# A change to a kernel

A Trainium2 kernel in Tile. Each change is traced through the code before it is run; then its result is given, and at the end why.

## The inputs

From the reference program:

~~~python
D_MODEL = 1024
BATCH = 1
SEQ = 256
DEPTH = 2
BLOCK_Q = 128
EPS = 1e-6
NEG = -1e30
D_FF = 2816
MLA_HEADS = 8
MLA_Q_RANK = 256
MLA_KV_RANK = 128
MLA_NOPE = 64
MLA_ROPE = 32
MLA_V = 64
ROPE_THETA = 10000.0
SWA_HEADS = 8
SWA_KV_HEADS = 2
SWA_HD = 64
SWA_WINDOW = 128
NSA_HEADS = 8
NSA_KV_HEADS = 2
NSA_HD = 64
NSA_CMP_LEN = 32
NSA_CMP_STRIDE = 16
NSA_CMP_HIDDEN = 128
NSA_SEL_LEN = 64
NSA_TOPK = 16
NSA_WINDOW = 512
NSA_FORCE = 1e4
DIFF_HEADS = 4
DIFF_HD = 64
N_BUCKETS = 32
MAX_DIST = 128
N_BIAS_HEADS = SWA_HEADS + NSA_HEADS + DIFF_HEADS
N_BRANCH = 4
BRANCH_W = 512
IN_COLS = sum(COL_SIZES)
N_MIXERS = 2
N_ATTN_LAYERS = (DEPTH + 1) // 2
N_RET_LAYERS = DEPTH // 2
NORM_EPS = 1e-6
N_NORMS = 6
DILATED_GROUPS = ((128, 1), (512, 4), (2048, 16))
N_GROUPS = len(DILATED_GROUPS)
H_A = 16
DH_A = 64
D_A = H_A * DH_A
ATTN_IN_COLS = N_GROUPS * 3 * D_A
BLK = 64
NEG_INF = -1e30
NUM_BUCKETS = 32
REL_MAX_DISTANCE = 1024
H_R = 4
DK_R = D_MODEL // H_R
D_V = H_R * DV_R
def setup_inputs(seed=0):
    out = dict(first_inputs(seed))
    for name, value in second_inputs(seed + 1).items():
        if name != "x":
            out[name + "_2"] = value
    return out
def setup_inputs(seed=0):
    import zlib
    import numpy as np
    out = dict(_drawn_inputs(seed))
    spreads = {}
    factors = {'mla_q_norm': 5.474, 'swa_sinks': 3.882}
    for name, (base, spread) in spreads.items():
        noise = np.random.default_rng([zlib.crc32(name.encode()), seed]).standard_normal(out[name].shape)
        drawn = base * np.exp(spread * noise) if base else spread * noise
        out[name] = jnp.asarray(drawn.astype(out[name].dtype))
    for name, factor in factors.items():
        out[name] = (out[name] * factor).astype(out[name].dtype)
    return out
~~~

## The kernel

This version passes the check below. Parts that the changes do not touch are left out, as marked.

~~~python
import math
from collections import deque
from contextlib import ExitStack
from itertools import islice
import numpy as np
import concourse.bass as bass
import concourse.bacc as bacc
import concourse.tile as tile
from concourse import mybir
from concourse.bass_utils import run_bass_kernel_spmd
FT = mybir.dt.float32
FR = mybir.dt.float32r
BF = mybir.dt.bfloat16
AF = mybir.ActivationFunctionType
OP = mybir.AluOpType
AX = mybir.AxisListType
S, D, DFF = 256, 1024, 2816
P = 128
KC = D // P
KF = DFF // P
# ... lines 21 to 61 left out
    for c0, rel, ok in ((0, off, np.abs(off) <= 64), (512, 2 * d, (d % 2 == 0) & (np.abs(d) < 128)),
                        (768, 2 * d, (d % 8 == 0) & (np.abs(d) < 128))):
# ... lines 64 to 83 left out
class Weave:
    def __init__(self):
        self.main, self.aux = deque(), deque()
    def add(self, *gens):
        self.main.extend(gens)
# ... lines 89 to 95 left out
    def fill(self, ns=math.inf):
        self.step(self.aux)
        while ns > 0 and (n := self.step(self.main)) is not None:
# ... lines 99 to 101 left out
            self.step(self.main)
    def drain(self):
        self.fill()
        while self.step(self.aux) is not None:
            pass
# ... lines 107 to 112 stand in the diff
        self.const = pool("const", bufs=1)
        self.ring = pool("ring", bufs=3)
        self.act = pool("act", bufs=1)
        self.nrm = pool("nrm", bufs=2)
        self.psum = pool("psum", bufs=8, space=bass.MemoryType.PSUM)
        self.dram = pool("dram", bufs=1, space=bass.MemoryType.DRAM)
        nc = self.nc
        self.ident = self.const.tile([P, P], FT, name="ident")
        nc.sync.dma_start(self.ident, a["c_ident"])
        self.mhalf = self.const.tile([P, 8], FT, name="mhalf")
        nc.gpsimd.memset(self.mhalf, -0.5)
        self.h = [self.act.tile([P, D], FT, name=f"h{t}") for t in range(2)]
# ... lines 125 to 129 left out
    def bank(self, tag):
        return self.psum.tile([P, 512], FT, tag=tag, name="bank", bufs={"a": 3, "s": 3, "o": 2}[tag])
    def unit(self, parts, n, fix=None, moves=None, place=None):
        nc = self.nc
        w = self.ring.tile([P, 2048], FT, tag="w", name="w")
        hi, lo = (place(x) if place else self.ring.tile([P, 2048], FR, tag=x, name=x) for x in ("hi", "lo"))
        for dst, src in parts(w):
# ... lines 137 to 142 left out
        for dst, src in moves:
            nc.scalar.activation(dst(hi), src(w), AF.Copy)
            nc.vector.tensor_sub(dst(lo), src(w), dst(hi).bitcast(FT))
        return hi, lo
    def unit_kc(self, src, k, c, place=None, cuts=1):
        n = k // cuts
        hi, lo = self.unit(lambda w: [(w[:, i * c:(i + n) * c].rearrange("p (k c) -> p k c", k=n), src[:, i:i + n])
                                      for i in range(0, k, n)], k * c, place=place)
        v = lambda t: t[:, :k * c].rearrange("p (k c) -> p k c", k=k)
        return v(hi), v(lo)
    def mm3(self, out, s, m, start, stop):
        (sh, sl), (mh, ml) = s, m
        self.mm(out, sh, mh, start, False)
        self.mm(out, sh, ml, False, False)
        self.mm(out, sl, mh, False, stop)
    def mm(self, out, s, m, start=True, stop=True):
        i = self.nc.tensor.matmul(out, s, m, start=start, stop=stop)
        name = out.tensor.name
        if start and name in self.last:
            self.tc.add_manual_dep(i.ins, self.last[name], NOSYNC)
        self.last[name] = self.newest = i.ins.name
    def split(self, dst, sl, src):
        hi, lo = dst
# ... lines 166 to 172 stand in the diff
        nc = self.nc
        r = self.nrm.tile([P, 1], FT, tag=tag, name="rstd", bufs=4)
        nc.vector.scalar_tensor_tensor(r, ss[:, 0:1], EPS, ss[:, 1:2], op0=OP.add, op1=OP.add)
        nc.gpsimd.tensor_tensor(r, r, self.mhalf[:, 0:1], op=OP.pow)
        return r
    def pow_rstd(self, x):
        self.nc.vector.tensor_scalar(x, x, EPS, None, op0=OP.add)
        self.nc.gpsimd.tensor_tensor(x, x, self.mhalf[:, :x.shape[1]], op=OP.pow)
    def meansq(self, x, acc, n, scale=1.0):
        junk = self.nrm.tile([P, 512], BF, tag="junk", name="junk", bufs=1)
        self.nc.scalar.activation(junk[:, :x.shape[1]], x, AF.Square, scale=scale / math.sqrt(n), accum_out=acc)
    def ss_tile(self, tag):
        return self.nrm.tile([P, 2], FT, tag=tag, name="ss", bufs=4)
    def half(self, c):
        return slice(512 * c, 512 * c + 512)
    def h_stats(self, t, c):
        if c == 0:
            self.ss[t] = self.ss_tile("ssh")
        self.meansq(self.h[t][:, self.half(c)], self.ss[t][:, c:c + 1], D)
    def xT_tiles(self):
        hi = self.act.tile([P, KC, S], FR, tag="xhi", name="xhi")
        lo = self.act.tile([P, KC, S], FR, tag="xlo", name="xlo")
        return hi, lo
    def norm_T(self, t, g, xT):
        nc = self.nc
        r = self.rstd(self.ss[t])
        U = []
# ... lines 200 to 206 left out
    def to_T(self, u, xT, k0, t, behind=None):
        nc = self.nc
        n = u.shape[1] // P
        ps = self.bank("s")
        for j in range(n):
            i = nc.tensor.transpose(ps[:, P * j:P * j + P], u[:, P * j:P * j + P], self.ident)
            if behind:
                self.tc.add_manual_dep(i.ins, behind, NOSYNC)
        self.split(xT, (slice(None), slice(k0, k0 + n), slice(t * P, t * P + P)),
                   ps[:, :P * n].rearrange("p (k c) -> p k c", k=n))
    def swiglu_p(self, G, U, n):
        nc = self.nc
        th = self.ffn.tile([P, 512], FT, tag="th", name="th")
# ... lines 220 to 224 left out
    def ffn_phase(self, x_gain, wg, wu, wd, finish, ahead, meanwhile=None, first=False):
        tc, nc = self.tc, self.nc
        with tc.tile_pool(name="ffn", bufs=2) as self.ffn:
            place = lambda x: self.ffn.tile([P, 2048], FR, tag="unit" + x, name=x, bufs=2)
            xT, self.xT = self.xT, None
            if xT is None:
                xT = self.xT_tiles()
# ... lines 232 to 235 left out
            pT = (self.ffn.tile([P, KF, S], FR, tag="pThi", name="pThi", bufs=1),
                  self.ffn.tile([P, KF, S], FR, tag="pTlo", name="pTlo", bufs=1))
# ... lines 238 to 272 left out
    def rows_out(self, yT, nk, src, finish, last=4, tags="os", place=None, even=False):
# ... lines 274 to 278 left out
        for k in range(0, nk - last, 2):
            u = self.unit_kc(src(k, 2), 2, D)
# ... lines 281 to 285 left out
        U = [self.unit_kc(src(k, 2), 2, D, place if place and k >= nk - (2 if even else 4) else None) for k in range(nk - last, nk, 2)]
        ks = range(nk - last, nk)
        order = [(0, c, k) for k in ks for c in range(2)] if even else [(0, c, k) for c in range(2) for k in ks]
        order += [(1, c, k) for k in ks[:-2] for c in range(2)] + [(1, c, k) for c in range(2) for k in ks[-2:]]
        for i, (t, c, k) in enumerate(order):
            mul(U[(k - ks[0]) // 2], k % 2, k, t, c)
            if k == nk - 1:
# ... lines 293 to 295 left out
    def add_scaled(self, scale):
        def finish(t, c, acc):
            h = self.h[t][:, self.half(c)]
            self.nc.vector.scalar_tensor_tensor(h, acc, scale, h, op0=OP.mult, op1=OP.add)
            self.h_stats(t, c)
# ... lines 301 to 307 stand in the diff
            h = self.h[t][:, self.half(c)]
            nc.vector.scalar_tensor_tensor(h, acc, scale, h, op0=OP.mult, op1=OP.add)
            self.h_stats(t, c)
            v = V[c] = self.ffn.tile([P, 512], FT, tag="th", name="v")
            nc.vector.tensor_mul(v, h, fg[:, self.half(c)])
            if c == 0:
                S2[t] = self.ss_tile("ssf")
            self.meansq(v, S2[t][:, c:c + 1], D)
# ... lines 316 to 318 left out
            r2 = self.nrm.tile([P, 1], FT, tag="rstdf", name="r2", bufs=4)
            nc.vector.tensor_add(s2[:, 0:1], s2[:, 0:1], s2[:, 1:2])
            nc.vector.scalar_tensor_tensor(r2, s2[:, 0:1], r, r, op0=OP.mult, op1=OP.mult)
            self.pow_rstd(r2)
            nc.vector.tensor_mul(r2, r2, r)
            for c in range(2):
                u = self.nrm.tile([P, 512], FT, tag="u", name="u", bufs=2)
                nc.vector.scalar_tensor_tensor(u, V[c], r2, g[:, self.half(c)], op0=OP.mult, op1=OP.mult)
                self.to_T(u, xT, 4 * c, t)
                nc.scalar.activation(self.h[t][:, self.half(c)], V[c], AF.Copy, scale=r)
        return finish
    def add_normed(self, g, scale, weight, store=False):
        st = {}
# ... lines 332 to 380 left out
    def bias1(self):
# ... lines 382 to 392 left out
        self.mm(b[:20, :384], tab, oh)
# ... lines 394 to 402 left out
    def bcast(self, src, n, name, tag=None, pool=None):
        t = (pool or self.mx).tile([P, n], FT, tag=tag or name, name=name)
        self.nc.sync.dma_start(t, bass.AP(tensor=src.tensor, offset=src.offset, ap=[[0, P], [1, n]]))
        return t
    def stats(self):
        return tuple(self.mx.tile([P, 2, 8], FT, tag=x, name=x, bufs=3) for x in ("m", "den"))
    def softmax1(self, q, k, T, st, h, sink=None):
        nc = self.nc
        m, den = st
# ... lines 412 to 418 stand in the diff
            nc.scalar.activation(e[:, c], e[:, c], AF.Exp, bias=m[:, t, h:h + 1], scale=-1.0,
                                 accum_out=den[:, t, h:h + 1])
        return e
    def flip1(self, e):
# ... lines 423 to 442 stand in the diff
        w = y.shape[1] // n
# ... lines 444 to 450 stand in the diff
        rec = self.mx.tile([P, 2, 8], FT, tag="rec", name="rec", bufs=2)
        self.nc.vector.reciprocal(rec, den)
        for t in range(2):
            y = self.y_tile()
            self.scaled_heads(y, O[t], rec[:, t])
            self.to_T(y, yT, 0, t)
    def project(self, w, c, xT, b, j, k0=0, nk=KC, first=True, last=True):
        o = b[:, 256 * j:256 * j + 256]
        for k in range(nk):
            self.mm3(o, (w[0][:, k, c], w[1][:, k, c]), (xT[0][:, k0 + k], xT[1][:, k0 + k]),
                     first and k == 0, last and k == nk - 1)
    def tok_lead(self, units, width, xT, t):
        b = self.bank("a")
        ts = slice(t * P, t * P + P)
        for i, u in enumerate(units):
            for k in range(4):
                self.mm3(b[:, :width], (xT[0][:, 4 * i + k, ts], xT[1][:, 4 * i + k, ts]),
                         (u[0][:, k, :width], u[1][:, k, :width]), i == 0 and k == 0, i == 1 and k == 3)
        return b
    def unit4(self, parts, c, fix=None):
        v = lambda t: t[:, :4 * c].rearrange("p (k c) -> p k c", k=4)
        hi, lo = self.unit(lambda w: parts(v(w)), 4 * c, None if fix is None else lambda w: fix(v(w)))
        return v(hi), v(lo)
    def mix1(self, l):
        tc, nc, a, weave = self.tc, self.nc, self.a, self.weave
        with tc.tile_pool(name="mix", bufs=1) as self.mx:
            mx = self.mx
            win = a["w_in"][l]
            xT = self.xT_tiles()
            g = self.gain(a["norm_g"][l, 1])
            for t in range(2):
                self.norm_T(t, g, xT)
# ... lines 483 to 497 stand in the diff
                    parts = lambda w: [(w.rearrange("p (k g c) -> p k g c", k=8, g=2)[:, :, g],
                                        cols(c0 + 256 * g + 128 * i, c0 + 256 * g + 128 * i + 128)) for g in range(2)]
                    move = lambda j: (lambda x: x.rearrange("p (j k g c) -> p j k g c", j=2, k=8, g=2)[:, j],
                                      lambda x: x.rearrange("p (k g j c) -> p j k g c", j=2, k=8, g=2)[:, j])
                    u = tuple(x.rearrange("p (j k c) -> p j k c", j=2, k=8)
                              for x in self.unit(parts, 2048, None, [move(0), move(1)]))
                    b = self.bank("a")
                    for j in range(2):
                        for k in range(KC):
                            self.mm3(b[:, 256 * j:256 * j + 256], tuple(x[:, j, k] for x in u),
                                     (xT[0][:, k], xT[1][:, k]), k == 0, k == KC - 1)
                        yield 2600
                    nc.scalar.activation(qT[:, 2 * i:2 * i + 2], b.rearrange("p (j c) -> p j c", j=2), AF.Copy,
                                         scale=-0.125)
            def keys(name, srcs):
                n = len(srcs)
                wv = lambda w: w[:, :1024 * n].rearrange("p (k g c) -> p k g c", k=8, g=n)
                u = self.unit(lambda w: [(wv(w)[:, :, i], cols(c, c + 128)) for i, c in enumerate(srcs)], 1024 * n)
                b = self.bank("a")
                for j in range(n):
                    for k in range(KC):
                        self.mm3(b[:, 256 * j:256 * j + 256], tuple(wv(x)[:, k, j] for x in u),
                                 (xT[0][:, k], xT[1][:, k]), k == 0, k == KC - 1)
                    yield 2600
                x = R[name] = mx.tile([P, n, S], FT, tag=name, name=name)
                nc.vector.tensor_copy(x, b[:, :256 * n].rearrange("p (j c) -> p j c", j=n))
            def mla_in():
# ... lines 525 to 527 left out
                U = [self.unit4(lambda w, i=i: [(w[:, :, 0:416], rows(i, 0, 416))], 448, swap) for i in range(2)]
# ... lines 529 to 531 left out
                cT = R["cT"] = tuple(mx.tile([P, 3, S], FR, tag="cT" + s, name="cT" + s) for s in ("hi", "lo"))
                B = []
                for t in range(2):
# ... lines 535 to 537 left out
                    parts = ((0, 256), (256, 128))
# ... lines 539 to 554 left out
                krt = mx.tile([P, 1, S], FT, tag="krt", name="krt")
# ... lines 556 to 560 left out
                x = mx.tile([P, 2, S], FT, tag="rot", name="rot")
# ... lines 562 to 564 left out
            def mla_up():
                cT, kT = R["cT"], R["kT"]
                def uq_parts(w):
                    wv = w.rearrange("p (k h c) -> p k h c", k=2, h=8)
                    src = a["mla_w_uq"][l].rearrange("(k p) (h c) -> p k h c", p=P, h=8)
# ... lines 570 to 607 left out
            def diff_in():
                dqk = R["dqk"] = mx.tile([P, 2, 4, S], FT, tag="q8", name="dqk")
                for i in range(4):
                    u = self.unit_kc(cols(2488 + 256 * i, 2744 + 256 * i), KC, 256)
                    b = self.bank("a")
                    for j in range(2):
                        self.project(u, slice(128 * j, 128 * j + 128), xT, b, j)
                        yield 2600
                    nc.scalar.activation(dqk[:, i // 2, 2 * (i % 2):2 * (i % 2) + 2],
                                         b.rearrange("p (j c) -> p j c", j=2), AF.Copy, scale=-0.125 if i < 2 else 1.0)
            merged = mx.tile([P, KC, S], FT, name="merged")
            TH = {}
            def gate(i, cs=range(0, D, 256)):
                wg = a["w_gate"][l, i]
                for c in cs:
                    u = self.unit_kc(wg[:, c:c + 256].rearrange("(k p) c -> p k c", p=P), KC, 256)
                    b = self.bank("a")
                    for j in range(2):
                        self.project(u, slice(P * j, P * j + P), xT, b, j)
                        yield 2600
                    th = TH[i, c] = mx.tile([P, 512], FT, tag="th", name="th", bufs=4)
# ... lines 629 to 640 stand in the diff
                        self.project(u, slice(c0, c0 + P), yT, b, j, 0, 4)
                    ms = merged[:, c // P:c // P + 2]
                    mf = ms.rearrange("p k c -> p (k c)")
                    if i == first:
                        nc.vector.scalar_tensor_tensor(mf, th, 1.0, b, op0=OP.add, op1=OP.mult)
                    else:
                        nc.vector.scalar_tensor_tensor(th, th, 1.0, b, op0=OP.add, op1=OP.mult)
                        nc.vector.tensor_add(mf, mf, th)
                    if mT is not None:
                        self.split(mT, (slice(None), slice(c // P, c // P + 2)), ms)
                    yield 2600
            first = 1
# ... lines 653 to 663 stand in the diff
            tiles = {}
            def bias(h):
                if h not in tiles:
# ... lines 667 to 695 stand in the diff
            T = self.bias1_tile(20, 1)
            qT, kT, v = R["qT"], R["kT"], R["v"]
            def mla(h):
                hs = slice(64 * h, 64 * h + 64)
                return (lambda: self.softmax1(qT[0:96, h], kT[0:96, h], T[:, 0], st_a, h),
                        self.flip1, lambda e: self.pv1(e, (v[0][:, hs], v[1][:, hs]), O_a, hs))
            self.attend([mla(h) for h in range(8)], 3600)
            weave.drain()
            yT = self.yT_tiles()
# ... lines 705 to 739 stand in the diff
            lp = self.bcast(a["diff_lambda"][l], 256, "lp", "cg").rearrange("p (i d) -> p i d", i=4)
            lam = mx.tile([P, 4], FT, name="lam")
            for i in range(2):
                nc.vector.tensor_tensor_reduce(lp[:, 2 * i], lp[:, 2 * i], lp[:, 2 * i + 1], 1.0, 0.0,
                                               OP.mult, OP.add, accum_out=lam[:, i:i + 1])
            nc.scalar.activation(lam[:, 0:2], lam[:, 0:2], AF.Exp)
            nc.vector.tensor_sub(lam[:, 2:3], lam[:, 0:1], lam[:, 1:2])
            nc.vector.tensor_scalar(lam[:, 2:3], lam[:, 2:3], lam_init, None, op0=OP.add)
# ... lines 748 to 754 stand in the diff
                                       2 * h + i) for i in range(2)]
                    ds = st_d[1][:, :, 2 * h:2 * h + 2]
                    nc.vector.reciprocal(ds, ds)
                    nc.vector.tensor_scalar(ds[:, :, 1], ds[:, :, 1], lam[:, 2:3], None, op0=OP.mult)
                    for t, c in enumerate((slice(0, 128), slice(128, 384))):
                        nc.vector.tensor_scalar(E[1][:, c], E[1][:, c], ds[:, t, 1:2], None, op0=OP.mult)
                        nc.vector.scalar_tensor_tensor(E[0][:, c], E[0][:, c], ds[:, t, 0:1], E[1][:, c],
                                                       op0=OP.mult, op1=OP.subtract)
                    return E[0]
                hs = slice(P * h, P * h + P)
                return weights, self.flip1, lambda e: self.pv1(e, (vd[0][:, hs], vd[1][:, hs]), O_d, hs)
            self.attend([diff(h) for h in range(4)], 7500)
            yT = self.yT_tiles()
            Y = []
            for t in range(2):
                y = self.y_tile()
                Y.append(y)
                x = mx.tile([P, 512], FT, tag="rot", name="x")
                r = mx.tile([P, 4], FT, tag="rd", name="r", bufs=2)
                nc.scalar.activation(x, O_d[t], AF.Square, scale=P ** -0.5)
                nc.vector.tensor_reduce(r, x.rearrange("p (h d) -> p h d", h=4), axis=AX.X, op=OP.add)
                self.pow_rstd(r)
                nc.vector.tensor_scalar(r, r, 1.0 - lam_init, None, op0=OP.mult)
                self.scaled_heads(y, O_d[t], r, 4)
                yv = y.rearrange("p (h d) -> p h d", h=4)
                nc.vector.tensor_tensor(yv, yv, sub[:, None, :].to_broadcast([P, 4, P]), op=OP.mult)
            for t in range(2):
                weave.fill(5000 - 2500 * t)
                self.to_T(Y[t], yT, 0, t, self.newest)
            self.debug("yd", yT)
            weave.drain()
# ... lines 786 to 792 stand in the diff
        nc.sync.dma_start(cm, a["c_cmask"])
        w2 = mx.tile([P, 2, 64], FT, name="w2")
        nc.sync.dma_start(w2, a["nsa_cmp_w2"][l].rearrange("i h d -> h i d"))
        for i in range(2):
# ... lines 797 to 801 left out
            nc.tensor.transpose(b[:, 0:16], ps, self.ident[0:16, 0:16])
            nc.vector.tensor_copy(B[:, :, 30], b[:, 0:16])
            for r in range(2):
                for g in range(2):
                    src = nkv[64 * g:64 * g + 64, i]
                    sv = bass.AP(tensor=src.tensor, offset=src.offset + r, ap=[src.ap[0], [2, 16], [16, 15]])
# ... lines 808 to 821 left out
            nc.vector.tensor_scalar(x[:, :, 0:15], hb[:, 0:30].rearrange("p (g c) -> p g c", g=2), pos, None, op0=OP.add)
            nc.vector.tensor_mul(y, x, x)
            nc.vector.tensor_scalar(y, y, 0.044715, 1.0, op0=OP.mult, op1=OP.add)
            nc.vector.tensor_mul(y, y, x)
            nc.scalar.activation(y, y, AF.Tanh, scale=math.sqrt(2.0 / math.pi))
            nc.vector.scalar_tensor_tensor(y, y, 1.0, x, op0=OP.add, op1=OP.mult)
            nc.vector.tensor_scalar(y, y, 0.5, None, op0=OP.mult)
            H.append(y)
        b = self.bank("s")
        for g in range(2):
            self.mm(b[64 * g:64 * g + 64, 0:16], w2[:, 0], H[0][:, g])
# ... lines 833 to 836 left out
        yield 0
        hr = mx.tile([P, 2, 4, 16], FT, name="hr")
        nc.vector.tensor_copy(hr, H[1][:, :, None, :].to_broadcast([P, 2, 4, 16]))
        b = self.bank("s")
# ... lines 841 to 849 stand in the diff
            for j in range(4):
                c = P * t + 32 * j
                self.mm(SC[:, c:c + 32], nq[:, j, t * P:t * P + P], kc.rearrange("p g c -> p (g c)"))
        yield 0
        s = mx.tile([P, 2, 8, 16], FT, name="s")
        mask = lambda i: cm[:, i, :, None, :].to_broadcast([P, 2, 8, 16])
        mn = mx.tile([P, 2, 8], FT, name="mn")
        col = lambda x: x[:, :, :, None].to_broadcast([P, 2, 8, 16])
        for g in range(2):
            nc.vector.tensor_tensor(s[:, :, 4 * g:4 * g + 4],
                                    SC[:, :256].rearrange("p (t j g c) -> p g t j c", t=2, j=4, g=2)[:, g],
                                    mask(1)[:, :, 0:4], op=OP.add)
        nc.vector.tensor_reduce(mn, s, axis=AX.X, op=OP.min)
        nc.vector.tensor_tensor(s, s, col(mn), op=OP.subtract)
        nc.scalar.activation(s, s, AF.Exp, scale=-1.0)
        nc.vector.tensor_tensor(s, s, mask(0), op=OP.mult)
        nc.vector.tensor_reduce(mn, s, axis=AX.X, op=OP.add)
        nc.vector.tensor_scalar(mn, mn, 1.0, None, op0=OP.max)
        nc.vector.reciprocal(mn, mn)
        nc.vector.tensor_mul(mn, mn, gv[:, :, :, 0])
        nc.vector.tensor_tensor(s, s, col(mn), op=OP.mult)
        yield 0
# ... lines 872 to 886 stand in the diff
            n = yT[0].shape[1]
            x = self.mx.tile([P, n, S], FT, name="dbg")
            self.nc.vector.tensor_tensor(x, yT[0].bitcast(FT), yT[1].bitcast(FT), op=OP.add)
            self.nc.sync.dma_start(d, x)
    def mix2(self, l):
        post = self.gain(self.a["norm_gains_2"][l, 3], self.fin)
        with self.tc.tile_pool(name="mix2", bufs=2) as self.mx:
            (self.retention if l else self.dilated)(l, post)
    def bias2(self):
        nc, a = self.nc, self.a
        p = self.ffn
# ... lines 898 to 906 left out
        nc.tensor.transpose(b[:32, :48], tab, self.ident[:48, :48])
        tT = p.tile([32, 48], FT, name="tT", bufs=1)
        nc.vector.tensor_copy(tT, b[:32, :48])
        for c0, pieces in ((0, [(0, 512)]), (512, [(1, 256), (2, 256)])):
# ... lines 911 to 927 left out
    def dilated(self, l, post):
        tc, nc, a, mx, weave = self.tc, self.nc, self.a, self.mx, self.weave
        w = a["attn_w_in_2"][0]
        xT = self.xT_tiles()
# ... lines 932 to 936 left out
        yT = tuple(mx.tile([P, KC, S], FR, tag="yT" + s, name="yT", bufs=1) for s in ("hi", "lo"))
# ... lines 938 to 941 left out
        V, QK = {}, {}
        def values(qt, groups=range(3)):
            for gr in groups:
                u = self.unit_kc(cols(gr, 2, 256 * qt, 256), KC, 256)
                v = mx.tile([P, 2, 256], FT, tag=f"v{gr}", name="v")
                for t in range(2):
                    b = self.bank("a")
                    for k in range(KC):
                        s = tuple(x[:, k, t * P:t * P + P] for x in xT) if gr == 0 else tuple(x[:, k, t] for x in xP)
                        self.mm3(b[:, :256], s, (u[0][:, k], u[1][:, k]), k == 0, k == KC - 1)
                    nc.scalar.activation(v[:, t], b[:, :256], AF.Copy)
                    yield 2600
                V[qt, gr] = v
        def pair(qt, j, groups=range(3)):
            for gr in groups:
                v = lambda x: x.rearrange("p (k g c) -> p k g c", k=KC, g=2)
                u = self.unit(lambda w: [(v(w)[:, :, i], cols(gr, i, 256 * qt + 128 * j, 128)) for i in range(2)], 2048)
                b = self.bank("a")
                for i in range(2):
                    src = xT if i == 0 or gr == 0 else tuple(flat(x) for x in xP)
                    for k in range(KC):
                        self.mm3(b[:, 256 * i:256 * i + 256], tuple(v(x)[:, k, i] for x in u),
                                 (src[0][:, k], src[1][:, k]), k == 0, k == KC - 1)
                    yield 2600
                q, kk = (mx.tile([P, S], FT, tag=f"{n}{gr}", name=n) for n in ("q", "k"))
                nc.scalar.activation(q.rearrange("p (x a r) -> p x a r", x=2, r=2),
                                     b[:, :256].rearrange("p (a x r) -> p x a r", x=2, r=2), AF.Copy, scale=-0.125)
                nc.vector.tensor_copy(kk, b[:, 256:512])
                QK[qt, j, gr] = q, kk
        st, O, tiles = {}, {}, {}
# ... lines 972 to 987 left out
        def slot(qt, j, r, x):
# ... lines 989 to 991 left out
            def weights():
# ... lines 993 to 995 left out
                if r == 0 and x == 0:
                    st[qt, j] = mx.tile([P, 3, 2, 2], FT, tag="st", name="st")
                if x == 0:
                    tiles[r] = self.bias2_tile(4 * qt + hh)
                T = tiles[r]
# ... lines 1001 to 1006 left out
                m0, m1, den = (st[qt, j][:, i, r, x:x + 1] for i in range(3))
# ... lines 1008 to 1013 left out
            def flip(e):
                pt = self.bank("s")
                for i in range(4):
                    nc.tensor.transpose(pt[:, P * i:P * i + P], e[:, P * i:P * i + P], self.ident)
                eT = mx.tile([P, 512], FT, tag="eT", name="eT")
                nc.scalar.activation(eT, pt, AF.Copy)
                return eT
            def product(eT):
                if r == 0 and x == 0:
                    O[qt, j] = self.bank("o" if qt < 3 else "a")
                hs = slice(64 * hh, 64 * hh + 64)
                o = O[qt, j][:, 128 * x + 64 * r:128 * x + 64 * r + 64]
                v = [V[qt, i] for i in range(3)]
                for i, vi in enumerate((v[1][:, x, hs], v[2][:, x, hs], v[0][:, 0, hs], v[0][:, 1, hs])):
                    self.mm(o, eT[:, P * i:P * i + P], vi, i == 0, i == 3)
                if r == 1 and x == 1:
                    finish(qt, j)
            return weights, flip, product
        def reorder():
            for t in range(2):
                for i in range(2):
                    src, dst = ([x[:, :, P * t:P * t + P].rearrange("p k (a x r) -> p k x a r", x=2, r=2)[:, :, i]
# ... lines 1036 to 1046 left out
        slots = [slot(qt, j, r, x) for qt in range(4) for j in range(2) for r in range(2) for x in range(2)]
        self.attend(slots, lambda i: 5600 if i < 28 else 1300)
        weave.add(out)
        weave.drain()
    def decays(self):
        nc = self.nc
        src = self.a["ret_decay_logit_2"]
# ... lines 1054 to 1074 left out
    def retention(self, l, post):
        tc, nc, a, mx = self.tc, self.nc, self.a, self.mx
        w = a["ret_w_in_2"][0]
        xT = self.xT_tiles()
# ... lines 1079 to 1090 left out
        yT = tuple(mx.tile([P, 16, S], FR, tag="yT" + s, name="yT", bufs=1) for s in ("hi", "lo"))
        rows = lambda i, c0, c1: w[512 * i:512 * i + 512, c0:c1].rearrange("(k p) c -> p k c", p=P)
        cols = lambda c0, c1: w[:, c0:c1].rearrange("(k p) c -> p k c", p=P)
        def tok(c0):
            U = [self.unit_kc(rows(i, c0, c0 + 512), 4, 512) for i in range(2)]
            return [self.tok_lead(U, 512, xT, t) for t in range(2)]
        def values(h):
            v = tuple(mx.tile([P, 2, 512], FR, tag="v" + x, name="v", bufs=1) for x in ("hi", "lo"))
            for t, b in enumerate(tok(2048 + 512 * h)):
                self.split(v, (slice(None), t), b)
            return v
        def rotated(h, which):
            c0 = 1024 * which + 256 * h
# ... lines 1104 to 1108 left out
            A, B = (mx.tile([P, 2, S], FT, tag=f"rot{i}", name="rot", bufs=1) for i in range(2))
# ... lines 1110 to 1118 left out
                th = mx.tile([P, 512], FT, tag="th", name="th", bufs=4)
# ... lines 1120 to 1123 left out
        def weights(h, q, k):
            A = self.bank("s")
            for jt in range(2):
                for c in range(2):
                    self.mm(A[:, S * jt:S * jt + S], k[:, c, P * jt:P * jt + P], q[:, c], c == 0, c == 1)
            places = (((0, 256, 0, 0), (256, 384, 384, 0)), ((0, 128, 0, 128), (128, 384, 256, 0)))
            AD = []
            for d in range(2):
                x = mx.tile([P, 384], FT, tag="ad", name="ad", bufs=1)
                for c0, c1, a0, q0 in places[d]:
                    n = c1 - c0
                    nc.vector.tensor_mul(x[:, c0:c1], A[:, a0:a0 + n], DC[:, d, h, q0:q0 + n])
                y = tuple(mx.tile([P, 384], FR, tag=f"ad{s}{d}", name="ad", bufs=1) for s in ("hi", "lo"))
                self.split(y, slice(None), x)
                AD.append(y)
            return AD
# ... lines 1140 to 1174 left out
        self.weave.drain()
# ... lines 1176 to 1217 left out
~~~

## The check

Each version is built for the chip and then run in the instruction-level simulator with its race detector on. The run must end, and the outputs must be finite and agree with the reference within bounds. A version can fail by a data race, a semaphore race, a deadlock, NaN or inf, wrong values, a read of memory that it has not written, or a refusal by the build. The simulator fills memory that was never written with NaN and refuses most reads of bytes that still belong to an earlier tile. Tile gives a tile its slot at its first write; tiles of one tag take their slots in the order in which the code first writes them, while other ready work may be reordered; a deadlock over slots is found when the kernel is built. The race detector takes semaphore waits and drains, with what follows from them, as order. Queue order serves between TensorE's matmuls and transposes, except in the row-tile case below; on another engine it does not order a compute instruction's write after an earlier compute instruction's read, whatever the distance. It also counts as data races, when nothing orders them, two engines on one PSUM bank and 32-partition quadrant, reads included; two matmuls from different row tiles of one tiling mode into one bank and quadrant; and two Pool instructions in which different Q7 cores both read or both write the same 16 partitions, the cores being counted from each operand's start partition. A wait on an engine's compute instruction covers its earlier compute instructions. Most reads of SBUF or PSUM bytes last written under another tensor's name are refused, padding included.

## Change 1, to the kernel above

~~~diff
--- before.py
+++ after.py
@@ -107,6 +107,7 @@
 class Net:
     def __init__(self, ctx, tc, a, out):
         self.tc, self.nc, self.a, self.out = tc, tc.nc, a, out
+        self.flips = 0
         self.last, self.ss, self.fin, self.newest, self.xT = {}, {}, None, None, None
         self.weave = Weave()
         pool = self.pool = lambda name, **kw: ctx.enter_context(tc.tile_pool(name=name, **kw))
@@ -166,7 +167,7 @@
         self.nc.scalar.activation(hi[sl], src, AF.Copy)
         self.nc.vector.tensor_sub(lo[sl], src, hi[sl].bitcast(FT))
     def gain(self, src, pool=None):
-        g = (pool or self.nrm).tile([P, D], FT, tag="g", name="g", bufs=1 if pool else 2)
+        g = (pool or self.nrm).tile([P, D], FT, tag="g", name="g", bufs=1)
         self.nc.sync.dma_start(g, bass.AP(tensor=src.tensor, offset=src.offset, ap=[[0, P], [1, D]]))
         return g
     def rstd(self, ss, tag="rstd"):
@@ -301,7 +302,7 @@
         return finish
     def add_final(self, scale, final_gain, next_gain):
         nc = self.nc
-        fg, g = self.gain(final_gain), self.gain(next_gain)
+        fg, g = self.gain(final_gain, self.ffn), self.gain(next_gain)
         xT = self.xT = self.xT_tiles()
         V, S2 = {}, {}
         def finish(t, c, acc):
@@ -412,7 +413,7 @@
         sc = self.bank("s")
         self.mm(sc[:, 0:128], q[:, 0:128], k[:, 0:128])
         self.mm(sc[:, 128:384], q[:, 128:256], k)
-        e = self.mx.tile([P, 384], FT, tag="e", name="e", bufs=4)
+        e = self.mx.tile([P, 384], FT, tag="e", name="e", bufs=3)
         for t, (c, Tc) in enumerate(((slice(0, 128), T[:, 128:256]), (slice(128, 384), T))):
             nc.vector.tensor_tensor_reduce(e[:, c], sc[:, c], Tc, 1.0, 3e38 if sink is None else sink,
                                            OP.add, OP.min, accum_out=m[:, t, h:h + 1])
@@ -423,20 +424,38 @@
         pt = self.bank("s")
         for j in range(3):
             self.nc.tensor.transpose(pt[:, P * j:P * j + P], e[:, P * j:P * j + P], self.ident)
-        eT = self.mx.tile([P, 384], FT, tag="eT", name="eT", bufs=2)
+        self.flips += 1
+        eT = self.mx.tile([P, 384], FT, tag="eT" + ("hi", "lo")[self.flips % 2], name="eT")
         self.nc.scalar.activation(eT, pt[:, :384], AF.Copy)
         return eT
     def pv1(self, eT, v, O, c):
         self.mm(O[0][:, c], eT[:, 0:128], v[0])
         self.mm(O[1][:, c], eT[:, 128:256], v[0], True, False)
         self.mm(O[1][:, c], eT[:, 256:384], v[1], False, True)
+    def scaled(self, e, r):
+        self.nc.vector.tensor_scalar(e[:, 0:128], e[:, 0:128], r[:, 0:1], None, op0=OP.mult)
+        self.nc.vector.tensor_scalar(e[:, 128:384], e[:, 128:384], r[:, 1:2], None, op0=OP.mult)
+        return e
+    def flip2(self, i, e):
+        if i == 0:
+            self.pair = tuple(self.mx.tile([P, 2, 384], FR, tag="eT" + x, name="eT" + x) for x in ("hi", "lo"))
+        pt = self.bank("s")
+        for j in range(3):
+            self.nc.tensor.transpose(pt[:, P * j:P * j + P], e[:, P * j:P * j + P], self.ident)
+        self.split(self.pair, (slice(None), i), pt[:, :384])
+    def pv2(self, o, g, w, start, stop):
+        v = lambda t: tuple(x[:, t, w, 64 * g:64 * g + P] for x in self.V)
+        e = lambda c0, c1: tuple(x[:, :, c0:c1] for x in self.pair)
+        o = o.rearrange("p (j c) -> p j c", j=2)
+        self.mm3(o, v(0), e(0, 256), start, False)
+        self.mm3(o[:, :, 128:256], v(1), e(256, 384), False, stop)
     def attend(self, slots, ns):
         late = None
         for i, (weights, flip, product) in enumerate(slots + [(None,) * 3]):
             e = weights() if weights else None
             eT = late[0](late[2]) if late else None
             self.weave.fill(ns(i) if callable(ns) else ns)
-            if late:
+            if late and late[1]:
                 late[1](eT)
             late = (flip, product, e)
     def scaled_heads(self, y, O, r, n=8):
@@ -444,7 +463,8 @@
         self.nc.vector.tensor_tensor(y.rearrange("p (h d) -> p h d", h=n), O.rearrange("p (h d) -> p h d", h=n),
                                      r[:, :, None].to_broadcast([P, n, w]), op=OP.mult)
     def y_tile(self):
-        return self.mx.tile([P, 512], FT, tag="y", name="y", bufs=2)
+        self.flips += 1
+        return self.mx.tile([P, 512], FT, tag="eT" + ("hi", "lo")[self.flips % 2], name="y")
     def yT_tiles(self):
         return tuple(self.mx.tile([P, 4, S], FR, tag="yT" + s, name="yT" + s) for s in ("hi", "lo"))
     def finish_y(self, O, den, yT):
@@ -483,15 +503,15 @@
             rows = lambda i, c0, c1: win[512 * i:512 * i + 512, c0:c1].rearrange("(k p) c -> p k c", p=P)
             cols = lambda c0, c1: win[:, c0:c1].rearrange("(k p) c -> p k c", p=P)
             R = {}
-            def values(name, parts, width, n):
+            def values(parts, width, keep):
                 U = [self.unit4(lambda w, i=i: parts(i, w), width) for i in range(2)]
-                R[name] = []
                 for t in range(2):
-                    b = self.tok_lead(U, width, xT, t)
-                    v = mx.tile([P, n], FT, tag=f"{name}{t}", name=name)
-                    nc.scalar.activation(v[:, :width], b[:, :width], AF.Copy)
-                    R[name].append(v)
+                    keep(t, self.tok_lead(U, width, xT, t))
                     yield 10 * width
+            def keep_v(t, b):
+                v = mx.tile([P, 512], FT, tag=f"v{t}", name="v")
+                nc.scalar.activation(v, b, AF.Copy)
+                R.setdefault("v2", []).append(v)
             def heads_q(name, c0):
                 qT = R[name] = mx.tile([P, 4, S], FT, tag="q4", name="qT", bufs=2)
                 for i in range(2):
@@ -629,12 +649,17 @@
                     nc.scalar.activation(th, b, AF.Tanh, scale=0.5)
             def branch(i, yT, mT=None):
                 wb = a["w_branch"][l, i]
+                def parts(w, c):
+                    if i in (1, 2):
+                        return [(w[64 * g:64 * g + 64], wb[256 * g:256 * g + 256, c:c + 512].rearrange("(k p) c -> p k c", p=64))
+                                for g in range(2)]
+                    return [(w, wb[:, c:c + 512].rearrange("(k p) c -> p k c", p=P))]
                 for c in range(0, D, 256):
                     if (i, c) not in TH:
                         yield from gate(i, [c])
                     th = TH[i, c]
                     if c % 512 == 0:
-                        u = self.unit_kc(wb[:, c:c + 512].rearrange("(k p) c -> p k c", p=P), 4, 512)
+                        u = self.unit4(lambda w: parts(w, c), 512)
                     b = self.bank("a")
                     for j in range(2):
                         c0 = c % 512 + P * j
@@ -653,11 +678,22 @@
             def vparts(i, w):
                 return [(w[:, :, 0:128], rows(i, 1056, 1184)), (w[:, :, 128:256], rows(i, 2080, 2208)),
                         (w[:, :, 256:408], rows(i, 2336, 2488))]
-            weave.add(values("vv", vparts, 408, 408), keys("sk", [928]), heads_q("sq", 416))
+            V = self.V = tuple(mx.tile([P, 2, 3, 192], FR, name="V" + x) for x in ("hi", "lo"))
+            for x in V:
+                nc.vector.memset(x[:, :, :, 64:128].bitcast(FT), 0.0)
+            gates = mx.tile([P, 2, 24], FT, name="gates")
+            def keep_vv(t, b):
+                v = lambda x: x[:, t].rearrange("p w (s d) -> p w s d", s=3)[:, :, 0:3:2]
+                src = b[:, :384].rearrange("p (w g d) -> p w g d", w=3, g=2)
+                nc.scalar.activation(v(V[0]), src, AF.Copy)
+                nc.vector.tensor_sub(v(V[1]), src, v(V[0]).bitcast(FT))
+                nc.scalar.activation(gates[:, t], b[:, 384:408], AF.Tanh, scale=0.5)
+            weave.add(values(vparts, 408, keep_vv), keys("sk", [928]), heads_q("sq", 416))
             weave.drain()
-            sq, sk, vv = R["sq"], R["sk"], R["vv"]
-            nsink = self.bcast(a["swa_sinks"][l], 8, "nsink")
-            nc.vector.tensor_scalar(nsink, nsink, -1.0, None, op0=OP.mult)
+            sq, sk = R["sq"], R["sk"]
+            sink = self.bcast(a["swa_sinks"][l], 8, "sink")
+            nsink = mx.tile([P, 8], FT, name="nsink")
+            nc.vector.tensor_scalar(nsink, sink, -1.0, None, op0=OP.mult)
             weave.add(mla_in(), keys("nkv", [1696, 1824]), heads_q("nq", 1184), mla_up(), keys("nk", [1952, 2208]))
             st = self.stats()
             O = [self.bank("o") for _ in range(2)]
@@ -667,29 +703,30 @@
                     t = self.bias1_tile(h, 2)
                     tiles[h], tiles[h + 1] = t[:, 0], t[:, 1]
                 return tiles[h]
+            yT = self.yT_tiles()
+            def pair(h, i, w, weights, start, stop):
+                g, p = h // 4, h % 4 // 2
+                def product(e):
+                    self.pv2(O[p], g, w, start, stop)
+                    if stop is True:
+                        self.split(yT, (slice(None), slice(2 * p, 2 * p + 2)), O[p].rearrange("p (j c) -> p j c", j=2))
+                return [(lambda j=j: weights(h + j), lambda e, j=j: self.flip2(j, e), (None, product)[j]) for j in range(2)]
             def swa(h):
                 g, j = divmod(h, 4)
                 gs = slice(64 * g, 64 * g + 64)
-                hs = slice(64 * h, 64 * h + 64)
-                return (lambda: self.softmax1(sq[gs, j], sk[gs, 0], bias(h), st, h, nsink[:, h:h + 1]),
-                        self.flip1, lambda e: self.pv1(e, (vv[0][:, gs], vv[1][:, gs]), O, hs))
-            self.attend([swa(h) for h in range(8)], 4500)
-            m, den = st
-            nc.vector.tensor_tensor(m, m, nsink[:, None, :].to_broadcast([P, 2, 8]), op=OP.subtract)
-            nc.scalar.activation(m, m, AF.Exp)
-            nc.vector.tensor_add(den, den, m)
-            yT = self.yT_tiles()
-            self.finish_y(O, den, yT)
+                e = self.softmax1(sq[gs, j], sk[gs, 0], bias(h), st, h, nsink[:, h:h + 1])
+                r = mx.tile([P, 2], FT, tag="r", name="r", bufs=2)
+                nc.scalar.activation(r, st[0][:, :, h], AF.Exp, bias=sink[:, h:h + 1])
+                nc.vector.tensor_add(r, r, st[1][:, :, h])
+                nc.vector.reciprocal(r, r)
+                return self.scaled(e, r)
+            self.attend([x for p in range(2) for g in range(2) for x in pair(4 * g + 2 * p, 0, 0, swa, g == 0, g == 1)], 4500)
             self.debug("yb", yT)
             weave.drain()
-            gates = mx.tile([P, 2, 24], FT, name="gates")
-            for t in range(2):
-                nc.scalar.activation(gates[:, t], vv[t][:, 384:408], AF.Tanh, scale=0.5)
             nc.vector.tensor_scalar(gates, gates, 0.5, 0.5, op0=OP.mult, op1=OP.add)
             gv = gates.rearrange("p t (h i) -> p t h i", i=3)
             nq, nk = R["nq"], R["nk"]
-            OC = []
-            weave.aux.append(self.compressed(l, R["nkv"], nq, gv, OC))
+            weave.aux.append(self.compressed(l, R["nkv"], nq, gv, R))
             weave.add(branch(1, yT))
             st_a = self.stats()
             O_a = [self.bank("o") for _ in range(2)]
@@ -705,35 +742,28 @@
             self.finish_y(O_a, st_a[1], yT)
             self.debug("ya", yT)
             dvp = lambda i, w: [(w, rows(i, 3512, 4024))]
-            weave.add(diff_in(), values("v", dvp, 512, 512), branch(0, yT))
-            yT2 = None
-            for hf in range(2):
-                st_s, st_w = self.stats(), self.stats()
-                O_s, O_w = self.bank("o"), self.bank("o")
-                views = [[o.rearrange("p (t c) -> p t c", t=2)[:, t] for t in range(2)] for o in (O_s, O_w)]
-                def nsa(h, i):
+            weave.add(diff_in(), values(dvp, 512, keep_v), branch(0, yT))
+            O = [self.bank("o") for _ in range(2)]
+            st = [self.stats() for _ in range(2)]
+            def nsa(i):
+                def weights(h):
                     g, j = divmod(h, 4)
                     gs = slice(64 * g, 64 * g + 64)
-                    vs = slice(128 + 128 * i + 64 * g, 192 + 128 * i + 64 * g)
-                    return (lambda: self.softmax1(nq[gs, j], nk[gs, i], bias(8 + h), (st_s, st_w)[i], j), self.flip1,
-                            lambda e: self.pv1(e, (vv[0][:, vs], vv[1][:, vs]), views[i], slice(64 * j, 64 * j + 64)))
-                self.attend([nsa(4 * hf + j, i) for j in range(4) for i in range(2)], 3900)
-                if hf:
-                    weave.drain()
-                    yT2 = self.yT_tiles()
-                for i, s in enumerate((st_s, st_w)):
-                    nc.vector.reciprocal(s[1][:, :, 0:4], s[1][:, :, 0:4])
-                    nc.vector.tensor_mul(s[1][:, :, 0:4], s[1][:, :, 0:4], gv[:, :, 4 * hf:4 * hf + 4, 1 + i])
-                for t in range(2):
-                    x = mx.tile([P, 512], FT, tag="rot", name="x")
-                    for i, (s, o) in enumerate(((st_s, O_s), (st_w, O_w))):
-                        self.scaled_heads(x[:, 256 * i:256 * i + 256], views[i][t], s[1][:, t, 0:4], 4)
-                    oc = OC[t][:, 256 * hf:256 * hf + 256]
-                    nc.vector.tensor_add(oc, oc, x[:, 0:256])
-                    nc.vector.tensor_add(oc, oc, x[:, 256:512])
-            yT = yT2
-            for t in range(2):
-                self.to_T(OC[t], yT, 0, t)
+                    e = self.softmax1(nq[gs, j], nk[gs, i], bias(8 + h), st[i], h)
+                    r = mx.tile([P, 2], FT, tag="r", name="r", bufs=2)
+                    nc.vector.reciprocal(r, st[i][1][:, :, h])
+                    nc.vector.tensor_mul(r, r, gv[:, :, h, 1 + i])
+                    return self.scaled(e, r)
+                return weights
+            self.attend([x for p in range(2) for g in range(2) for i in range(2)
+                         for x in pair(4 * g + 2 * p, i, 1 + i, nsa(i), g + i == 0, False)], 3900)
+            weave.drain()
+            yT = self.yT_tiles()
+            for p in range(2):
+                for j in range(2):
+                    self.mm(O[p][:, 256 * j:256 * j + 256], R["cv"][:, 2 * p + j].rearrange("p g d -> p (g d)"),
+                            R["cp"].rearrange("p t q -> p (t q)"), False, j == 1)
+                self.split(yT, (slice(None), slice(2 * p, 2 * p + 2)), O[p].rearrange("p (j c) -> p j c", j=2))
             self.debug("yc", yT)
             weave.add(branch(2, yT), gate(3))
             lam_init = 0.8 - 0.6 * math.exp(-0.3 * l)
@@ -748,7 +778,7 @@
             sub = self.bcast(a["diff_subln"][l], P, "sub", "cq")
             O_d = [self.bank("o") for _ in range(2)]
             st_d = self.stats()
-            dqk, vd = R["dqk"], R["v"]
+            dqk, vd = R["dqk"], R["v2"]
             def diff(h):
                 def weights():
                     E = [self.softmax1(dqk[64 * i:64 * i + 64, 0, h], dqk[64 * i:64 * i + 64, 1, h], bias(16 + h), st_d,
@@ -786,7 +816,7 @@
             mT = self.xT_tiles()
             weave.add(branch(3, yT, mT), self.rows_out(mT, KC, rows_of(a["w_o"][l]), self.add_scaled(0.5)))
             weave.drain()
-    def compressed(self, l, nkv, nq, gv, OC):
+    def compressed(self, l, nkv, nq, gv, R):
         nc, a, mx = self.nc, self.a, self.mx
         H = []
         cm = mx.tile([P, 2, 2, 16], FT, name="cm")
@@ -841,9 +871,10 @@
         self.mm(b[:, 0:64], hr.rearrange("p g r c -> p (g r c)"), w2[:, 1])
         bd = mx.tile([P, 8], FT, name="bd")
         nc.sync.dma_start(bd, a["c_bd"])
-        V = mx.tile([P, 8, 64], FT, tag="krt", name="V")
-        nc.vector.tensor_tensor(V, b[:, None, 0:64].to_broadcast([P, 8, 64]), bd[:, :, None].to_broadcast([P, 8, 64]),
-                                op=OP.mult)
+        V = R["cv"] = mx.tile([P, 4, 2, 64], FT, tag="krt", name="V")
+        for g in range(2):
+            nc.vector.tensor_tensor(V[:, :, g], b[:, None, 0:64].to_broadcast([P, 4, 64]),
+                                    bd[:, 4 * g:4 * g + 4, None].to_broadcast([P, 4, 64]), op=OP.mult)
         yield 0
         SC = self.bank("s")
         for t in range(2):
@@ -872,15 +903,9 @@
         b = self.bank("s")
         for t in range(2):
             nc.tensor.transpose(b[:, P * t:P * t + P], s[:, t].rearrange("p h c -> p (h c)"), self.ident)
-        pT = mx.tile([P, 2, P], FT, name="pT")
+        pT = R["cp"] = mx.tile([P, 2, P], FT, name="pT")
         nc.vector.tensor_copy(pT, b[:, :256].rearrange("p (t q) -> p t q", t=2))
         yield 0
-        for t in range(2):
-            b = self.bank("s")
-            self.mm(b, pT[:, t], V.rearrange("p h d -> p (h d)"))
-            o = mx.tile([P, 512], FT, tag="cT" + ("hi", "lo")[t], name="oc")
-            nc.scalar.activation(o, b, AF.Copy)
-            OC.append(o)
     def debug(self, name, yT):
         if "dbg" in self.a and name in self.a["dbg"]:
             d = self.a["dbg"][name]
~~~

### Trace

1. Hunks in order.
- `__init__`: counter `self.flips`.
- `gain`: tag "g" in `nrm` goes from 2 slots to 1; `add_final` takes `fg` from `self.ffn`.
- `softmax1`: "e" 4 to 3 slots. `flip1`: tag "eT" becomes "eThi"/"eTlo" by parity.
- New `scaled`, `flip2`, `pv2`; `attend` skips a None product; `y_tile` moves to the eT tags.
- `values`, `keep_v`, `keep_vv`: V tiles [128,2,3,192] FR with a zero middle; `gates` written early.
- `branch`: weight rows permuted for i = 1, 2.
- SWA and NSA rewritten on O[0], O[1]; `compressed` leaves `R["cv"]`, `R["cp"]`; diff reads `R["v2"]`.

2. Is `self.ffn` open when `add_final` runs? Its body sets `self.xT = self.xT_tiles()`, while `ffn_phase` begins with `xT, self.xT = self.xT, None`. An eager call would hand the phase unwritten tiles, so the passing code must call it inside the phase. The pool is open there. With one "g" slot in `nrm`, `g` waits for earlier `norm_T` reads, which do not need it. Some other gain calls lie in left-out lines; no other printed line holds two.

3. Does "e" with 3 slots lock in diff? Slot i writes E0, E1; E1 dies at the `scalar_tensor_tensor` into E0. While slot 1 writes its two, only E0 of slot 0 is also live: 3. Even if the fourth tile took E0's slot, its release needs only the slot-0 transposes and an "s" bank, neither of which needs the new e. Closed. SWA and NSA hold two.

4. eT tags, one slot each, largest tile 2*384*4 = 3072 bytes. In `attend` trip 1: weights(1), `flip2(0,e0)` takes the pair, no product. Trip 2: weights(2), `flip2(1,e1)`, then pv2. Trip 3: the new pair waits for that pv2, which precedes it. Last trip: weights None, flip2(1), product. `flip1` alternates, each tile released by pv1. Diff holds both `Y` tiles at once; two consecutive `y_tile` calls get different parity, so different slots.

5. Space in mix: added V 2*4608 = 9216, pairs 6144, r and nsink under 100 before padding. Removed eT 3072, y 4096, vv 3264, one e 1536, one g 4096: 16064 against about 15460. In ffn, `fg` adds 4096 where `nrm` lost 4096. No growth.

6. V contents. The memset writes columns 64:128 of all 2*3 blocks. `keep_vv` writes `[:, :, 0:3:2]`, that is 0:64 and 128:192, from `b[:, :384]` as (w 3, g 2, d 64). `vparts` puts SWA at 0, selection at 128, window at 256, gates at 384:408, so w = 0 and 1+i are right. All 192 columns are written for t = 0, 1 before `weave.drain()` ends. Slice 64g:64g+128 gives [v0|0] for g=0 and [0|v1] for g=1. The memset goes through a float32 view; zero is exact either way. The Trainium skill does not say whether float32r asks more of its writer.

7. pv2 shapes. eT columns 0:128 are queries 0:128 on keys 0:128; 128:256 are queries 128:256 on keys 0:128; 256:384 the same queries on keys 128:256. So v(0) with 0:256 gives out [128,2,256], N = 512, exactly one bank; v(1) with 256:384 adds to `o[:, :, 128:256]`. Contraction is over 128 keys. Correct.

8. Does accumulation survive? SWA p=0: g=0 starts with a matmul over all 512 columns and 128 partitions, and later ones use start False. By the Trainium skill's PSUM page, the first clears the bank's bits and sets those of its columns, and later matmuls add. No second start touches O[p]. In NSA, start holds only at g+i = 0; the final `self.mm(O[p]...)` calls have start False and add, j=0 on 0:256 and j=1 on 256:512. Those are fp32 operands landing in fp32 PSUM. The TensorE page has matmuls complete in program order, and all these span 128 rows, so no row tile conflict. The other group's partitions receive zeros.

9. Heads. `pair(4g+2p)` covers h = 4g+2p+j, output partition 64g+d, column block j. `yT` chunk is 2p+j. `branch` loads `w[64g:64g+64]` from rows 256g + 64k + d, and k = 2p+j gives 64h+d. Matches. The two DMAs fill all 128 partitions before the hi/lo reads. Branches 0 and 3 keep the old layout through `to_T`.

10. Compressed: V[:, j, g] = b * bd[:, 4g+j]; lhsT `cv[:, 2p+j]` flattened is 128 columns (g d); rhs `cp` is [(h c), 256 queries]. Same heads as O[p]. `R["cv"]` in tag "krt" follows `mla_in`'s tile. `cp` exists because the aux generator is drained by `weave.drain()` before the read.

11. Sink: m = min(-s, -sink) = -max; r = exp(m + sink) + den, then reciprocal, equal to the old form. `sink` is no longer overwritten. NSA: r = gate/den with `gv[..., 1+i]`, as before; `gates` gets its 0.5x+0.5 after SWA and before its readers. `scaled` covers 0:128 with r[:,0] and 128:384 with r[:,1], the t = 0 and t = 1 parts.

12. Bias and closures. SWA order 0,1,4,5,2,3,6,7 loads even pairs; NSA uses each pair for i=0 then i=1. `O`, `st` and `yT` are rebound only after `attend` returns, and every product has run by then. `stop is True` holds only for SWA, so NSA never writes the old `yT`. Untagged V tiles are named apart, like `h{t}` in a one-slot pool.

13. PSUM: "o" holds two banks each for SWA, then MLA, NSA and diff; each set is released by its split or `scaled_heads`. In `split`, ScalarE then VectorE read O[p]; the second takes hi as input, so they are ordered, and the first waits on TensorE. "s" holds scores and pt, each released by its reader.

14. Weighing: no fault found. The riskiest new access is the whole-bank accumulation in O[p] across groups, closed by the single start that covers all 512 columns. What remains is the memset through a float32 view and unseen gain callers. The forecast is a pass.

Verdict before the run: it passes the check (chance of passing: 77 in 100).

### Result

The version passed the check.

## Why change 1 passed

A near version deadlocked:

~~~text
DeadlockException: Deadlock detected!
Tile g_15268 (needed by I-15269, InstDMACopy from kernel.py::171) is waiting for a slot of tag 'g' (without tag= or offset=, a tile's tag is its name) of pool 'nrm' (bufs=1); all of that tag's slots are held by g_15266.
Tile v_15715 (needed by I-15716, InstTensorTensor from kernel.py::313) is waiting for a slot of tag 'th' of pool 'ffn' (bufs=2); all of that tag's slots are held by v_15622, v_15648.
Tile w_16190 (needed by I-16193, InstDMACopy from kernel.py::138) is waiting for a slot of tag 'w' (without tag= or offset=, a tile's tag is its name) of pool 'ring' (bufs=3); all of that tag's slots are held by w_15809, w_16061, w_16122.
[cut]
~~~

From that version to this one:

~~~diff
--- before.py
+++ after.py
@@ -303,5 +303,5 @@
     def add_final(self, scale, final_gain, next_gain):
         nc = self.nc
-        fg, g = self.gain(final_gain), self.gain(next_gain)
+        fg, g = self.gain(final_gain, self.ffn), self.gain(next_gain)
         xT = self.xT = self.xT_tiles()
         V, S2 = {}, {}
~~~

The place most likely to break is `add_final`, which takes two gains while `gain` now gives `nrm` tag "g" one slot. `finish` reads `fg` in `nc.vector.tensor_mul(v, h, fg[:, self.half(c)])` on every call, and reads `g` when it forms `u`. `self.gain(final_gain, self.ffn)` gives `fg` its own slot in another pool, so both can be live.

The near version has both in `nrm`, and its message shows the cycle. g_15268 waits for the slot held by g_15266. v_15715, of tag "th", waits while v_15622 and v_15648 hold both slots. Those are likely the first row tile's two halves in `V`. They stay held until `scalar_tensor_tensor(u, V[c], r2, g[...])` and the Copy into `self.h[t]` have read them, and the first of these needs `g`. The held g_15266 is likely `fg`, which cannot be released before the second row tile's products, and these need the "th" slots. The w_16190 wait is likely downstream.

The rule, a slot being freed only after all its tile's readers, comes from Tile's description and the message. The kernel before the change was protected by `bufs=1 if pool else 2`. The near version fails at build, so nothing reaches a chip.

The trace in hindsight. The forecast was right. Step 2 decided it by placing `fg` in the open `ffn` pool. It did not trace why two gains in one slot would lock: `fg` is read for both row tiles, `g` is needed after the first, and "th" has two slots. Recounted for step 5: V 2 x 4608 = 9216, the pairs 6144, removals 3072 + 4096 + 3264 + 1536 + 4096 = 16064. Step 2 inferred the call place of `add_final` from the printed handling of `self.xT`, and could not see the gain callers in left-out lines; the pass settles that no gain caller locks. It also settles, for this check only, the doubt about the memset through a float32 view.

To carry over. When a tag loses a slot, list the tiles of that tag that one closure reads across its calls, and check whether releasing the first needs work that waits for the second, through any other full tag such as "th".
